# A change to a kernel

A Trainium2 kernel in raw Bass. Each change is traced through the code before it is run; then its result is given, and at the end why.

## The inputs

From the reference program:

~~~python
D_MODEL = 1024
BATCH = 1
SEQ = 256
DEPTH = 2
GRID_W = 64
CTX_LEN = 256
HEAD_DIM = 64
MIX_W = D_MODEL
Q_BLOCK = 128
ROPE_THETA = 10000.0
DIFF_HEADS = MIX_W // 2 // (2 * HEAD_DIM)
DIFF_QK = DIFF_HEADS * 2 * HEAD_DIM
DIFF_V = DIFF_HEADS * 2 * HEAD_DIM
GQA_HEADS = MIX_W // 2 // HEAD_DIM
GQA_KV_HEADS = max(1, GQA_HEADS // 4)
GQA_GROUP = GQA_HEADS // GQA_KV_HEADS
GQA_Q = GQA_HEADS * HEAD_DIM
GQA_KV_W = GQA_KV_HEADS * HEAD_DIM
AB_Q = DIFF_QK + GQA_Q
AB_KV = DIFF_QK + DIFF_V + 2 * GQA_KV_W
AB_OUT = DIFF_V + GQA_Q
WINDOW = 128
WIN_HEADS = MIX_W // 2 // HEAD_DIM
WIN_KV_HEADS = max(1, WIN_HEADS // 4)
WIN_GROUP = WIN_HEADS // WIN_KV_HEADS
WIN_Q = WIN_HEADS * HEAD_DIM
WIN_KV_W = WIN_KV_HEADS * HEAD_DIM
NA_HEADS = MIX_W // 2 // HEAD_DIM
NA_W = NA_HEADS * HEAD_DIM
NA_ROWS_MAX = 8
NA_COLS = 16
CD_Q = WIN_Q + NA_W
CD_KV = 2 * WIN_KV_W + 2 * NA_W
CD_OUT = WIN_Q + NA_W
N_GROUPS = 4
EXPERTS_PER_GROUP = 8
TOP_K_IN_GROUP = 2
MOE_BLOCK = 128
def setup_inputs(seed=0):
    out = dict(first_inputs(seed))
    for name, value in second_inputs(seed + 1).items():
        if name != "x":
            out[name + "_2"] = value
    return out
def setup_inputs(seed=0):
    import zlib
    import numpy as np
    out = dict(_drawn_inputs(seed))
    spreads = {}
    factors = {'mod_b': 5.454,
     'diff_lambda': 7.594,
     'diff_subln_g': 52.28,
     'gqa_qk_g': 63.425,
     'cd_w_out': 4.265,
     'win_sink': 40.815,
     'na_rpb': 51.881,
     'moe_b_group': 64.0,
     'moe_b_router': 54.472,
     'attn_sinks_2': 8.0}
    for name, (base, spread) in spreads.items():
        noise = np.random.default_rng([zlib.crc32(name.encode()), seed]).standard_normal(out[name].shape)
        drawn = base * np.exp(spread * noise) if base else spread * noise
        out[name] = jnp.asarray(drawn.astype(out[name].dtype))
    for name, factor in factors.items():
        out[name] = (out[name] * factor).astype(out[name].dtype)
    return out
~~~

## The kernel

This version passes the check below. Parts that the changes do not touch are left out, as marked.

~~~python
from contextlib import ExitStack
import numpy as np
import concourse.bass as bass
from concourse import mybir
ALU = mybir.AluOpType
ACT = mybir.ActivationFunctionType
AX = mybir.AxisListType
F32 = mybir.dt.float32
I32 = mybir.dt.int32
U32 = mybir.dt.uint32
P = 128
D = 1024
KC = D // P
TS = 256
HD = 64
DEPTH = 2
NE = 32
CAP = 64
# ... lines 19 to 24 left out
SCALE = HD ** -0.5
NEG = -1e30
LAM_INIT = 0.2
CONSTS = {}
def build_consts():
    parts, at = [], 0
# ... lines 31 to 71 left out
def program(nc, A, out):
    stack = ExitStack()
    with stack:
# ... lines 75 to 77 left out
        def sem(name):
            if name not in sems:
                sems[name] = stack.enter_context(nc.semaphore(name))
            return sems[name]
# ... lines 82 to 89 left out
        mods = sb("mods", [P, DEPTH, 6 * KC, 2])
        modb = sb("modb", [P, DEPTH, 6 * KC])
        lng = sb("lng", [P, 4, KC])
        lnb = sb("lnb", [P, 4, KC])
# ... lines 94 to 100 left out
        neglam = sb("neglam", [P, 4])
# ... lines 102 to 107 left out
        PS = stack.enter_context(nc.psum_tensor("PS", [P, 8, 512], F32))
# ... lines 109 to 117 left out
        def carve(at, *shape):
            n = int(np.prod(shape))
            v = W[:, at:at + n]
            names = "abcd"[:len(shape)]
            if len(shape) > 1:
                v = v.rearrange(f"p ({' '.join(names)}) -> p {' '.join(names)}",
                                **{names[i]: shape[i] for i in range(len(shape) - 1)})
            return v
        tiles = []
        def cols(name, w, n0, n=512):
            tiles.append((name, lambda r, n=n: r[:, 0:KC * n].rearrange("p (c n) -> p c n", c=KC),
                          w[:, n0:n0 + n].rearrange("(c p) n -> p c n", p=P)))
        def rows(name, w, k0, k=512):
# ... lines 131 to 144 stand in the diff
                for n0, n in ((0, 512), (512, 512), (1024, 256), (1280, 512), (1792, 512)):
                    cols("in1", w_in, n0, n)
            cols(f"out{l}", w_o, 0)
            cols(f"out{l}", w_o, 512)
            seg_start.append(len(tiles))
        for l in range(DEPTH):
            w = A["w_in_2"][l]
            for n0, n in ((0, 512), (512, 256), (2304, 512), (2816, 512), (3328, 512),
                          (768, 512), (1280, 512), (1792, 512)):
                cols(f"front_{l}", w, n0, n)
            for j in range(6):
                cols(f"front_{l}", w, 3840 + 512 * j)
            for br in "abc":
                rows(f"branch2_{l}", A[f"w_branch_{br}_2"][l], 0)
            cols(f"out2_{l}", A["w_out_2"][l], 0)
            cols(f"out2_{l}", A["w_out_2"][l], 512)
            for j in range(6):
                n = min(512, FFN - 512 * j)
                cols(f"ffn_gate_{l}", A["w_ffn_gate_2"][l], 512 * j, n)
                cols(f"ffn_up_{l}", A["w_ffn_up_2"][l], 512 * j, n)
            for j in range(6):
                rows(f"ffn_down_{l}", A["w_ffn_down_2"][l], 512 * j, min(512, FFN - 512 * j))
        SEG = [0, seg_start[0], seg_start[1], len(tiles)]
        def slot_of(seq):
            g = 0 if seq < SEG[1] else 1 if seq < SEG[2] else 2
            k = seq - SEG[g]
            return g, seq % RING, seq // RING + 1, k
        def loaded(slot):
# ... lines 173 to 179 stand in the diff
            def __init__(self, eng, name):
                self.eng, self.sem, self.n = eng, sem(name), 0
            def __call__(self, ins):
                self.n += 1
                ins.then_inc(self.sem, 1)
                self.eng.wait_ge(self.sem, self.n)
            def mark(self, ins):
                self.n += 1
                ins.then_inc(self.sem, 1)
# ... lines 189 to 192 left out
        def end_stage(eng, name):
            stage_count[name] = stage_count.get(name, 0) + 1
            eng.drain().then_inc(sem("stage_ended"), 1)
# ... lines 196 to 203 stand in the diff
        rpbT = carve(2048, 2, 8, TS)
        kT = carve(6144, 6, 512)
        V = carve(9216, 4, 512)
# ... lines 207 to 214 left out
        def proj_list(l):
            L = []
            def feat(tile, m, dst, n, rms=None, rope=False):
                L.append(dict(tile=tile, kind="f", m=m, dst=dst, n=n, rms=rms, rope=rope))
            def toks(tile, c0, n, dst, nt=4):
                for t in range(nt):
                    L.append(dict(tile=tile, kind="t", c0=c0, n=n, tt=t, dst=dst[:, t, 0:n], rms=None, rope=False))
# ... lines 222 to 231 left out
            elif l == 1:
# ... lines 233 to 237 left out
                toks(2, P, P, VS)
                for m in range(4):
                    feat(3, m, kT[:, m, :], 512)
# ... lines 241 to 246 stand in the diff
        kd2 = carve(3072, 2, TS)
        kraw2 = carve(3584, TS)
        va2 = carve(3840, 2, P)
# ... lines 250 to 261 left out
        def front_list():
            L = []
            def feat(tile, dst, count=4):
                for m in range(count):
                    L.append(dict(tile=tile, kind="f", c0=m * P, dst=dst[:, m, :]))
            def toks(tile, c0, n, dst):
                for t in range(2):
                    L.append(dict(tile=tile, kind="t", c0=c0, n=n, tt=t, dst=dst[:, t, :]))
# ... lines 270 to 361 left out
        def hv(T, c, buf=None):
            b = h if buf is None else buf
            return b[:, :, c, :] if T == 512 else b[:, 0, c, :]
        X = dict(xrow=carve(0, 4, D), xr=carve(4096, D), xT=carve(5120, KC, CAP), hid=carve(5632, 512),
# ... lines 366 to 369 left out
        R = {}
# ... lines 371 to 381 left out
        def att_total(s):
            u, j = len(UNITS[s]), len(comp_unit[s])
            return dict(scores=j, max=j, exp=j, probs=u, transposed=u, turned=u, pv=u, out=u)
        NORM = dict(mean=1, squared=KC, var=KC, std=1, centred=KC, scaled=KC, normed=KC)
        MIX = dict(NORM, mm=KC, gated=KC, z=KC)
        FAMILIES = {
            "projection": [("proj0", proj_total(PROJ[0])), ("proj1", proj_total(PROJ[1]))],
            "attention": [(s, att_total(s)) for s in ("att0", "att1")],
            "front": [(f"front_{l}", dict(mm=len(FRONT), evacuated=len(FRONT), doubled=1, scores=NP_, shifted=NP_, masked=NP_,
                                          exp=NP_, probs=NP_, turned=NP_, weights=NP_, pv=NP_, out=NP_, convolved=4))
                      for l in range(DEPTH)],
            "norm": [("mix0", MIX), ("moe0", dict(NORM, mm=0, gated=0, z=8)), ("mix1", MIX),
                     ("moe1", dict(NORM, mm=0, gated=0, z=4)),
                     ("mix2_0", dict(MIX, gated=0)), ("down_0", dict(NORM, mm=0, gated=0, z=KC)),
                     ("mix2_1", dict(MIX, gated=0)), ("down_1", dict(NORM, mm=0, gated=0, z=KC))],
            "branch": [(f"branch_{l}", dict(mm=24, gates=3, merged=24)) for l in range(DEPTH)],
            "ffn": [(f"ffn_{l}", dict(mm=2 * FC, silu=FC, hid=FC)) for l in range(DEPTH)],
        }
        family = {tag: f for f, L in FAMILIES.items() for tag, _ in L}
        def sig(tag, what):
            return sem(f"{family[tag]}_{what}")
        def at(tag, what, v):
            base = 0
            for t, totals in FAMILIES[family[tag]]:
                if t == tag:
                    return sig(tag, what), base + v
# ... lines 408 to 455 stand in the diff
                        pe.wait_ge(*at(tag, "squared", n_rms + 1))
                        if n_rms >= 2:
                            pe.wait_ge(*at(tag, "root", n_rms - 1))
# ... lines 459 to 461 left out
                def rotate(g):
                    nonlocal n_rope
                    if g >= 0 and L[g]["rope"]:
                        pe.wait_ge(*at(tag, "evacuated", g + 1))
# ... lines 466 to 469 left out
                        pe.matmul(PS[:, 6 + n_rope % 2, 0:TS], C("swap"), L[g]["dst"][:, 0:TS],
                                  start=True, stop=True).then_inc(sig(tag, "rotated"), 1)
                        n_rope += 1
# ... lines 473 to 484 stand in the diff
                            mm = pe.matmul(o, w[:, c, e["m"] * P:e["m"] * P + P], rhs,
# ... lines 486 to 498 stand in the diff
                end_stage(pe, "pe")
            def attention(stage):
                U, cu = UNITS[stage], comp_unit[stage]
                for i in range(len(U) + 3):
                    if i < len(U):
                        u = U[i]
                        for k, (q, kk) in enumerate(u["comps"]):
                            j = u["j0"] + k
# ... lines 507 to 510 left out
                    if 0 <= i - 2 < len(U):
# ... lines 512 to 516 left out
                        for kc in range(u["n"] // P):
                            mm = pe.transpose(PS[:, 4 + v % 2, kc * P:kc * P + P],
                                              UB["Pm"][:, u["j0"] % 4, kc * P:kc * P + P], ident)
# ... lines 520 to 553 left out
            def front(l):
                tag, U = f"front_{l}", PAIRS[l]
                w, cur = None, -1
                def dense(g):
# ... lines 558 to 561 left out
                    if g >= 2:
                        pe.wait_ge(*at(tag, "evacuated", g - 1))
# ... lines 564 to 575 left out
                for d in range(SLOTS):
                    dense(LEAD + d)
                    if d in score_at:
# ... lines 579 to 582 left out
                        if v == 8:
                            pe.wait_ge(*at(tag, "evacuated", LEAD + 10))
# ... lines 585 to 628 left out
            def moe(l):
# ... lines 630 to 642 left out
                def turn_rows(k):
                    hf, tt = divmod(k, nt)
# ... lines 645 to 671 left out
                  .then_inc(sem("orders"), 1)
# ... lines 673 to 687 left out
                with engine_loop(pe, 0, pairs) as i:
                    for s in range(2):
# ... lines 690 to 694 left out
                        loads = pe.snap(i * 16 + 16)
                        for q in (0, 1):
                            pe.wait_ge(moe_loaded(l, (r0 + 3 * s + q) % RING), loads)
                            pe.sem_inc(sem("pe_step"), 1)
                        with engine_loop(pe, 0, n) as k:
# ... lines 700 to 718 left out
                            pe.wait_ge(moe_loaded(l, (r0 + 3 * s + 2) % RING), loads)
# ... lines 720 to 731 left out
                for tt in range(nt):
                    pe.wait_ge(sem(f"mixed{l}"), tt + 1)
# ... lines 734 to 753 left out
            for l in range(DEPTH):
                front(l)
                tag = f"branch_{l}"
                for b, y in enumerate((ya2, cv2, yc2)):
# ... lines 758 to 760 left out
                    for m in range(KC):
# ... lines 762 to 767 left out
                        elif m in D_PS:
                            pe.wait_ge(*at(f"front_{l}", "evacuated", len(FRONT)))
# ... lines 770 to 778 left out
                for j in range(6):
                    nm = min(4, FC - 4 * j)
                    for part, nm_ in ((0, f"ffn_gate_{l}"), (1, f"ffn_up_{l}")):
                        w = take(nm_)
                        for m in range(nm):
# ... lines 784 to 786 left out
                            if j and part == 1:
                                pe.wait_ge(*at(tag, "hid", k - 3))
                            for c in range(KC):
                                mm = pe.matmul(PS[:, 4 * part + m, 0:TS], w[:, c, m * P:m * P + P], h[:, 0, c, :],
# ... lines 791 to 793 left out
                        release(*at(tag, "mm", g))
                for j in range(6):
# ... lines 796 to 806 left out
                    release(sem(f"down_{l}"), j + 1)
                norm(f"down_{l}", TS, lambda c: KC)
            assert taken[0] == len(tiles)
# ... lines 810 to 817 stand in the diff
                     (sinks[:, 8:24], A["attn_sinks"].to_broadcast([P, 16])),
                     (convw[:, :, :, :], A["convT"]), (carve(0, 256), A["diff_lambda"].to_broadcast([P, 256]))]
            act.dma_start(small[:, 0:16], A["cT"]).then_inc(sem("c_loaded"), 16)
            act.dma_start(cst[:, :], A["consts"]).then_inc(sem("consts_loaded"), 16)
            act.wait_ge(sem("c_loaded"), 16)
# ... lines 823 to 835 stand in the diff
            def project(tag, L, dup, rpb=False):
                if rpb:
                    act.wait_ge(sem("rpb_spread"), 16 * 7)
# ... lines 839 to 845 left out
                def root(g):
                    nonlocal n_rms
                    if g >= 0 and L[g]["rms"] is not None:
# ... lines 849 to 851 left out
                        act.activation(rs_b[:, n_rms % 2, :], PS[:, 4 + n_rms % 2, :], ACT.Sqrt, bias=C("eps_rms"))\
                           .then_inc(sig(tag, "root"), 1)
                        n_rms += 1
# ... lines 855 to 861 stand in the diff
                        act.wait_ge(*at(tag, "evacuated", g + 1))
                        act.activation(sq_b[:, n_sq % 2, :], e["dst"], ACT.Square).then_inc(sig(tag, "squared"), 1)
                        n_sq += 1
# ... lines 865 to 870 left out
                else:
                    act.wait_ge(*at(tag, "evacuated", len(L)))
                for kv in range(2):
                    for i in range(2):
                        act.activation(kd[halves(i), kv, 0:n], kr[halves(kv), 0:n], ACT.Copy)
                end_stage(act, "act")
            def attention(stage):
                U, cu = UNITS[stage], comp_unit[stage]
                B = att_bufs(ATT)
                for i in range(len(U) + 3):
                    if i < len(U):
                        u = U[i]
                        for j in range(u["j0"], u["j1"]):
# ... lines 884 to 887 left out
                            if u["sink"] is not None:
                                act.activation(small[:, 24 + j % 8:25 + j % 8], u["sink"], ACT.Exp,
                                               bias=small[:, 8 + j % 8:9 + j % 8])
# ... lines 891 to 907 left out
            def front(l):
                tag, U = f"front_{l}", PAIRS[l]
                def evacuate(g):
# ... lines 911 to 913 left out
                    act.activation(e["dst"], PS[:, D_PS[g % 2], 0:n], ACT.Copy).then_inc(sig(tag, "evacuated"), 1)
                for g in range(LEAD):
                    evacuate(g)
                    if g == 4:
                        act.wait_ge(*at(tag, "evacuated", 5))
                        for kv in range(2):
                            for i in range(2):
                                ins = act.activation(kd2[halves(i), kv, :], kraw2[halves(kv), :], ACT.Copy)
                        ins.then_inc(sig(tag, "doubled"), 1)
                for d in range(SLOTS):
# ... lines 924 to 932 left out
                    if d in value_at:
                        v = value_at[d]
                        act.wait_ge(*at(tag, "pv", v + 1))
                        act.activation(U[v]["out"], PS[:, V_PS[v % 2], 0:P], ACT.Copy).then_inc(sig(tag, "out"), 1)
                    if d in score_at:
# ... lines 938 to 943 left out
                        for i in range(2):
                            p = Sm2[:, v % 2, i, 0:n]
                            ins = act.activation(p, p, ACT.Exp, bias=small[:, 8 + b + i:9 + b + i], scale=SCALE,
                                                 accum_out=small[:, 16 + b + i:17 + b + i])
                        ins.then_inc(sig(tag, "exp"), 1)
# ... lines 949 to 956 left out
            def gated(tag, l, T):
                act.wait_ge(sem("router_cleared"), l + 1)
                act.dma_start(wgr[:, :, 0:4], A["wgT"][:, l]).then_inc(sem("router_weights"), 16)
                act.dma_start(wgr[:, :, 4:36], A["wrT"][:, l]).then_inc(sem("router_weights"), 16)
                act.dma_start(bgr[:, :], A["bgr"][l:l + 1, :].to_broadcast([P, 36])).then_inc(sem("router_weights"), 16)
                for g in range(KC):
# ... lines 963 to 965 left out
                    for s in range(T // TS):
                        ins = act.activation(carve(13824 + (g % 2) * 512 + s * TS, TS), PS[:, g, s * TS:s * TS + TS],
                                             ACT.Copy, scale=mods[:, l, 2 * KC + g, s:s + 1])
                    ins.then_inc(sig(tag, "gated"), 1)
            def norm(tag, T, gain, bias, last=True):
# ... lines 971 to 980 left out
                act.activation(carve(14848, T), PS[:, 1, 0:T], ACT.Sqrt, bias=C("eps_ln")).then_inc(sig(tag, "std"), 1)
# ... lines 982 to 987 left out
            def moe(l):
# ... lines 989 to 993 left out
                act.activation(X["LT"][:, 0:T], PS[:, 2, 0:T], ACT.Copy).then_inc(sem("logit_rows_copied"), 1)
                r1 = 0 if l == 0 else 8
                for k in range(2 * nt):
                    hf, tt = divmod(k, nt)
# ... lines 998 to 1009 left out
                act.dma_start(X["xr"][0:CAP, :], Xd[0:CAP, :]).then_inc(sem(f"xr_landed{l}"), 16)
# ... lines 1011 to 1013 left out
                act.dma_start(X["xr"][0:CAP, :], Xd[CAP:2 * CAP, :]).then_inc(sem(f"xr_landed{l}"), 16)
                pairs = act.value_load(np_i[0:1, 0:1], min_val=1, max_val=NE // 2)
                with engine_loop(act, 0, pairs) as i:
                    for s in range(2):
                        n = act.value_load(tab_i[0:1, bass.ds(i * 2 + s + NI, 1)], min_val=1, max_val=8)
                        b0 = act.value_load(tab_i[0:1, bass.ds(i * 2 + s + BI + 1, 1)], min_val=0, max_val=NBLK - 1)
                        with engine_loop(act, 0, n) as k:
# ... lines 1021 to 1024 left out
                            act.activation(X["sil"][CAP:P, :], PS[0:CAP, 2, :], ACT.Silu).then_inc(sem(f"silu{l}"), 1)
# ... lines 1026 to 1034 left out
                            act.activation(X["ysb"], PS[:, 6, :], ACT.Copy).then_inc(sem(f"y_copied{l}"), 1)
                            act.wait_ge(sem(f"y_copied{l}"), j2)
                            act.sem_inc(sem("act_step"), 1)
                            for h2 in range(2):
                                act.dma_start(Yd[bass.ds(b0 * CAP + k * CAP, CAP), h2 * 512:h2 * 512 + 512],
                                              X["ysb"][h2 * CAP:h2 * CAP + CAP, :]).then_inc(sem(f"y_stored{l}"), 16)
# ... lines 1041 to 1055 left out
            project("proj1", PROJ[1], (kraw, kT[:, 4:6, :], 512), rpb=True)
            attention("att1")
            gated("mix1", 1, TS)
            norm("mix1", TS, lng[:, 2, :], lnb[:, 2, :], last=False)
            moe(1)
            for l in range(DEPTH):
                front(l)
                tag = f"branch_{l}"
                act.wait_ge(*at(f"front_{l}", "evacuated", len(FRONT)))
# ... lines 1065 to 1075 left out
            act.dma_start(out, h[:, 0]).then_inc(sem("out_stored"), 16)
            act.wait_ge(sem("out_stored"), 16)
        @block.vector
        def _(dve):
# ... lines 1080 to 1115 stand in the diff
                        dve.wait_ge(*at(tag, "normed", c + 1))
                    for s in range(T // TS):
                        ins = dve.tensor_scalar(a[:, s, c, :], h[:, s, c, :], mods[:, l, (shift + 1) * KC + c, s:s + 1],
# ... lines 1119 to 1129 stand in the diff
                        dve.scalar_tensor_tensor(out=e["dst"], in0=e["dst"], scalar=qkg[:, e["rms"]:e["rms"] + 1],
                                                 in1=rs_b[:, n_rms % 2, :], op0=ALU.mult, op1=ALU.mult)\
                           .then_inc(sig(tag, "normed"), 1)
                        n_rms += 1
                    if e["rope"]:
                        d = e["dst"][:, 0:TS]
                        b = rp_b[:, n_rope % 2, :]
                        dve.wait_ge(*at(tag, "rotated", n_rope + 1))
                        dve.tensor_tensor(b, PS[:, 6 + n_rope % 2, 0:TS], C("sin"), ALU.mult)
# ... lines 1139 to 1144 stand in the diff
                S8 = lambda base, j: small[:, base + j % 8:base + j % 8 + 1]
                for i in range(len(U) + 1):
                    if stage == "att0" and i % 4 == 0 and 0 < i // 4 < 13:
                        copy_mod_row(1, i // 4 - 1)
                    if stage == "att0" and i % 4 == 2 and i > 4:
                        take_mod_tile(1, (i - 6) // 4)
                    if i < len(U):
                        u = U[i]
                        n = u["n"]
                        for j in range(u["j0"], u["j1"]):
# ... lines 1155 to 1165 left out
                            got_max = link.mark(dve.tensor_reduce(S8(0, j), src, AX.X, ALU.max))
                    if i >= 1:
                        pu = U[i - 1]
                        for j in range(pu["j0"], pu["j1"]):
# ... lines 1170 to 1173 left out
                    if i < len(U):
                        link.wait(got_max)
                        for j in range(u["j0"], u["j1"]):
# ... lines 1177 to 1181 left out
                    if i >= 1:
                        link.wait(got_sum)
                        n, j = pu["n"], pu["j0"]
# ... lines 1185 to 1187 left out
                        else:
                            scaled = link.mark(dve.tensor_scalar(S8(40, j + 1), S8(32, j + 1), neglam[:, 0:1], None, ALU.mult))
                            done = link.mark(dve.tensor_scalar(p, p, S8(32, j), None, ALU.mult))
                            link.wait(done)
                            dve.scalar_tensor_tensor(out=p, in0=B["Pm"][:, (j + 1) % 4, 0:n], scalar=S8(40, j + 1), in1=p,
# ... lines 1193 to 1199 stand in the diff
                def finish(v):
                    u, b = U[v], 2 * (v % 2)
                    dve.wait_ge(*at(tag, "exp", v + 1))
                    total, inverse = small[:, 16 + b:18 + b], small[:, 32 + b:34 + b]
# ... lines 1204 to 1206 left out
                    for i in range(2):
                        p = Sm2[:, v % 2, i, 0:u["n"]]
                        ins = dve.tensor_scalar(p, p, inverse[:, i:i + 1], None, ALU.mult)
                    ins.then_inc(sig(tag, "probs"), 1)
                for d in range(SLOTS + 1):
                    if d in score_at:
# ... lines 1213 to 1218 left out
                        for i in range(2):
                            ins = dve.scalar_tensor_tensor(out=Sm2[:, v % 2, i, 0:n], in0=u["mask"], scalar=u["slope"][i],
                                                           in1=PS[:, S_PS[i], 0:n], op0=ALU.mult, op1=ALU.add)
                        ins.then_inc(sig(tag, "shifted"), 1)
# ... lines 1223 to 1234 left out
                    if 24 <= d < 28:
                        m = d - 24
                        if m == 0:
                            dve.wait_ge(*at(tag, "evacuated", LEAD + 22))
# ... lines 1239 to 1269 left out
            def norm(tag, T):
# ... lines 1271 to 1274 left out
                for c in range(KC):
                    dve.tensor_tensor(hv(T, c), hv(T, c), o, ALU.subtract).then_inc(sig(tag, "centred"), 1)
# ... lines 1277 to 1283 left out
            def moe(l):
# ... lines 1285 to 1295 left out
                dve.tensor_tensor(ge, G, over4, ALU.subtract).then_inc(sem("group_max"), 1)
# ... lines 1297 to 1301 left out
                for t in range(nt):
                    ins = dve.tensor_tensor(R["em"][:, t, :].rearrange("p (g e) -> p g e", g=4),
# ... lines 1304 to 1306 left out
                for t in range(nt):
                    ins = dve.max(R["emx"][:, t, :], R["em"][:, t, :])
                link(ins)
                for t in range(nt):
                    ins = dve.max_index(eidx[:, t, :], R["emx"][:, t, :], R["em"][:, t, :])
# ... lines 1312 to 1315 left out
                for k in range(2):
                    ins = dve.tensor_tensor(A2[:, k], C("iota")[:, 0:NE].unsqueeze(1).to_broadcast([P, nt, NE]),
# ... lines 1318 to 1323 left out
                ins = dve.tensor_copy(pre[:, 0, :], both[:, 0, :])
                for t in range(1, nt - 1):
                    link(ins)
                    ins = dve.tensor_tensor(pre[:, t, :], pre[:, t - 1, :], both[:, t, :], ALU.add)
                ins.then_inc(sem("earlier_tiles"), 1)
# ... lines 1329 to 1335 left out
                dve.wait_ge(sem("orders"), l + 1)
# ... lines 1337 to 1350 left out
                SL = PS[:, 1, 0:NE * nt].rearrange("p (t e) -> p t e", e=NE)
                for k in range(2):
                    ins = dve.tensor_tensor(R["tmp"][:, k, 0:nt, :], A2[:, k], SL, ALU.mult)
                link(ins)
                for k in range(2):
                    ins = dve.tensor_reduce(R["dd"][:, k, 0:nt], R["tmp"][:, k, 0:nt, :], AX.X, ALU.add)
# ... lines 1357 to 1383 left out
                for tt in range(nt):
                    b = tt
                    dve.wait_ge(sem(f"y_gathered{l}_{tt}"), 32)
                    link(dve.tensor_scalar(X["y1"][:, b, :], X["y1"][:, b, :], w12[:, 0, tt:tt + 1], None, ALU.mult))
                    dve.scalar_tensor_tensor(out=X["y1"][:, b, :], in0=X["y2"][:, b, :], scalar=w12[:, 1, tt:tt + 1],
                                             in1=X["y1"][:, b, :], op0=ALU.mult, op1=ALU.add).then_inc(sem(f"mixed{l}"), 1)
# ... lines 1390 to 1454 left out
        def _(pool):
            link = Chain(pool, "pool_link")
            def idle(n):
                for _ in range(n):
                    end_stage(pool, "pool")
            def moe(l):
# ... lines 1461 to 1468 left out
                for tt in range(nt):
                    for k in range(2):
                        pool.indirect_dma_start(out=Xd[0:NBLK * CAP, :],
                                                out_offset=bass.IndirectOffsetOnAxis(ap=dest_i[:, k, tt:tt + 1], axis=0),
                                                in_=X["xrow"][:, tt, :], in_offset=None).then_inc(sem(f"x_scattered{l}"), 16)
                end_stage(pool, "pool")
                pool.wait_ge(sem("y_all"), l + 1)
                for tt in range(nt):
                    for k, y in enumerate((X["y1"], X["y2"])):
                        pool.indirect_dma_start(out=y[:, tt, :], out_offset=None, in_=Yd[0:NBLK * CAP, :],
# ... lines 1479 to 1485 stand in the diff
            for b in range(13):
                pool.dma_start(Xd[b * 256:b * 256 + 256, :].rearrange("(p r) n -> p r n", p=P),
                               zeros.unsqueeze(1).to_broadcast([P, 2, D])).then_inc(sem("blocks_zeroed"), 16)
            for b in range(NBLK * CAP // 256):
                pool.dma_start(Yd[b * 256:b * 256 + 256, :].rearrange("(p r) n -> p r n", p=P),
                               zeros.unsqueeze(1).to_broadcast([P, 2, D])).then_inc(sem("outs_zeroed"), 16)
            pool.wait_ge(sem("blocks_zeroed"), 16 * 13)
            moe(0)
            idle(2)
            moe(1)
            idle(2 * 2)
        @block.sync
        def _(sp):
            def load(seq):
                g, slot, n, k = slot_of(seq)
                name, view, src = tiles[seq]
                sp.dma_start(view(ring[:, slot, :]), src).then_inc(loaded(slot), 16)
            def expert(l, s, e, r0):
                for k, w in enumerate(("moe_w1", "moe_w3", "moe_w2")):
                    c = 4 if k == 2 else KC
                    if isinstance(e, int):
                        src = A[w][l, e].rearrange("(c p) n -> p c n", c=c)
                    else:
                        src = A[w][l, bass.ds(e, 1)].rearrange("a (c p) n -> p (a c) n", c=c)
                    yield k, ring[:, (r0 + 3 * s + k) % RING, :].rearrange("p (c n) -> p c n", c=c), src
            sp.wait_ge(sem("c_loaded"), 16)
            for g in range(3):
                for seq in range(SEG[g], SEG[g + 1]):
                    k = seq - SEG[g]
                    if g == 0 and k >= RING:
                        sp.wait_ge(*used[seq - RING])
# ... lines 1517 to 1526 left out
                    elif g > 0:
                        sp.wait_ge(*used[seq - RING])
                    load(seq)
                if g < 2:
                    l, r0 = g, SEG[g + 1] % RING
                    for seq in range(SEG[g + 1] - RING, SEG[g + 1]):
                        sp.wait_ge(*used[seq])
                    sp.wait_ge(sem("routed"), l + 1)
                    pairs = sp.value_load(np_i[0:1, 0:1], min_val=1, max_val=NE // 2)
                    with engine_loop(sp, 0, pairs) as i:
                        for s in range(2):
# ... lines 1538 to 1540 left out
                            for k, dst, src in expert(l, s, e, r0):
                                what = "w2_done" if k == 2 else "w13_done"
                                sp.wait_ge(sem(f"{what}{l}"), done)
                                sp.dma_start(dst, src).then_inc(moe_loaded(l, (r0 + 3 * s + k) % RING), 16)
# ... lines 1545 to 1584 left out
~~~

## The check

Each version is built for the chip and then run in the instruction-level simulator with its race detector on. The run must end, and the outputs must be finite and agree with the reference within bounds. A version can fail by a data race, a semaphore race, a deadlock, NaN or inf, wrong values, a read of memory that it has not written, or a refusal by the build. The simulator fills memory that was never written with NaN and refuses most reads of bytes that still belong to an earlier tile.

## Change 1, to the kernel above

~~~diff
--- before.py
+++ after.py
@@ -131,14 +131,16 @@
             c = k // P
             tiles.append((name, lambda r, c=c: r[:, 0:c * D].rearrange("p (c n) -> p c n", c=c),
                           w[k0:k0 + k, :].rearrange("(c p) n -> p c n", p=P)))
-        for j in range(12):
+        for j in range(4):
             cols("mod0", A["mod_w"][0], 512 * j)
         seg_start = []
         for l in range(DEPTH):
             w_in, w_o = (A["ab_w_in"][0], A["ab_w_out"][0]) if l == 0 else (A["cd_w_in"][0], A["cd_w_out"][0])
             if l == 0:
-                for n0, n in ((0, 512), (512, 512), (1024, 512), (1536, 512), (2048, 256)):
+                for i, (n0, n) in enumerate(((0, 512), (512, 512), (1024, 512), (1536, 512), (2048, 256))):
                     cols("in0", w_in, n0, n)
+                    for j in range(4 + 2 * i, min(6 + 2 * i, 12)):
+                        cols("mod0", A["mod_w"][0], 512 * j)
                 for j in range(12):
                     cols("mod1", A["mod_w"][1], 512 * j)
             else:
@@ -173,7 +175,7 @@
             return sem(f"tile_loaded_{slot}")
         def moe_loaded(l, slot):
             return sem(f"expert_tile_loaded_{l}_{slot}")
-        used = []
+        used = {}
         def engine_loop(eng, start, end):
             return nc.Fori(start, end, engines=[eng.engine], hint_back_edge=True)
         class Chain:
@@ -196,8 +198,10 @@
             eng.wait_ge(sem("stage_ended"), 4 * stage_count[name])
         mrow = carve(4096, 2, 512)
         cc = carve(5120, KC, 32)
-        MODS_PS = [PS[:, 0, 0:96], PS[:, 7, 0:8]]
-        ROW_PS = [[PS[:, 2, :], PS[:, 3, :]], [PS[:, 7, :], PS[:, 7, :]]]
+        def row_bank(l, j):
+            return PS[:, 7 if l else 3 if j >= 4 else 2 + j % 2, :]
+        def mods_bank(l, j):
+            return PS[:, 7, 0:8] if l else PS[:, 3, 0:8] if j >= 4 else PS[:, 4 + j % 2, 0:8]
         block = stack.enter_context(nc.Block())
         qT = carve(0, 8, 512)
         q1T = carve(0, 8, TS)
@@ -241,6 +245,7 @@
                 toks(4, 0, 512, V)
             return L
         PROJ = [proj_list(0), proj_list(1)]
+        BANKS = dict(proj0=3, proj1=4)
         qa2 = carve(0, 4, TS)
         qc2 = carve(1024, 4, TS)
         kc2 = carve(2048, 4, TS)
@@ -408,48 +413,49 @@
                 base += totals[what]
         @block.tensor
         def _(pe):
-            taken = [0]
+            taken, held = [0], []
             def take(name):
                 seq = taken[0]
                 assert tiles[seq][0] == name, (tiles[seq][0], name)
-                assert len(used) == seq
+                held.append(seq)
                 g, slot, n, _ = slot_of(seq)
                 pe.wait_ge(loaded(slot), 16 * n)
                 taken[0] += 1
                 return tiles[seq][1](ring[:, slot, :])
-            def release(s, v):
-                used.append((s, v))
+            def release(s, v, newest=False):
+                used[held.pop(-1 if newest else 0)] = (s, v)
             pe.wait_ge(sem("cc_cleared"), 1)
             pe.wait_ge(sem("silu_c"), 1)
             def modulation_rows(l, j):
                 w = take(f"mod{l}")
-                if l == 0 and j >= 2:
+                if l == 0 and 2 <= j < 4:
                     pe.wait_ge(sem("mod_row_copied"), j - 1)
-                if l == 1 and j >= 1:
-                    pe.wait_ge(sem("mod_taken"), j)
+                if l or j >= 4:
+                    pe.wait_ge(sem("mod_taken"), 12 * l + j)
                 for c in range(KC):
                     g = 32 * (c % 4)
-                    mm = pe.matmul(ROW_PS[l][j % 2][g:g + 32, :], cc[:, c, :], w[:, c, :], start=(c < 4), stop=(c >= 4),
+                    mm = pe.matmul(row_bank(l, j)[g:g + 32, :], cc[:, c, :], w[:, c, :], start=(c < 4), stop=(c >= 4),
                                    skip_group_check=True)
                 mm.then_inc(sem("mod_rows"), 1)
-                release(sem("mod_rows"), 12 * l + j + 1)
+                release(sem("mod_rows"), 12 * l + j + 1, newest=True)
             def modulation_turn(l, j):
                 pe.wait_ge(sem("mod_row_copied"), 12 * l + j + 1)
-                j0 = 4 * j if l == 0 else 0
+                if l == 0 and 2 <= j < 4:
+                    pe.wait_ge(sem("mod_taken"), j - 1)
                 for m in range(4):
-                    mm = pe.matmul(MODS_PS[l][:, (j0 + m) * 2:(j0 + m) * 2 + 2], mrow[:, j % 2, m * P:m * P + P],
+                    mm = pe.matmul(mods_bank(l, j)[:, 2 * m:2 * m + 2], mrow[:, j % 2, m * P:m * P + P],
                                    C("pick_side"), start=True, stop=True)
                 mm.then_inc(sem("mods_mm"), 1)
             pe.wait_ge(sem("consts_loaded"), 16)
-            for j in range(12):
+            for j in range(4):
                 modulation_rows(0, j)
                 if j:
                     modulation_turn(0, j - 1)
-            modulation_turn(0, 11)
-            end_stage(pe, "pe")
+            modulation_turn(0, 3)
             def project(tag, L, tile_name, x, wide):
                 n_rms = n_rope = 0
                 w, cur = None, -1
+                banks = BANKS[tag]
                 def stats(g):
                     nonlocal n_rms
                     if g >= 0 and L[g]["rms"] is not None:
@@ -473,12 +479,14 @@
                 for g, e in enumerate(L):
                     if e["tile"] != cur:
                         w, cur = take(tile_name), e["tile"]
-                    if g >= 4:
-                        pe.wait_ge(*at(tag, "evacuated", g - 3))
+                    if g >= banks:
+                        pe.wait_ge(*at(tag, "evacuated", g - banks + 1))
                     for c in range(KC):
+                        if tag == "proj0" and g == 0:
+                            pe.wait_ge(sem("first_a_ready"), c + 1)
                         if e["kind"] == "f":
                             T = e["n"]
-                            o = PS[:, g % 4, 0:T]
+                            o = PS[:, g % banks, 0:T]
                             rhs = x[:, :, c, :] if T == 512 else x[:, 0, c, :]
                             if T == 512:
                                 o = o.rearrange("p (s t) -> p s t", s=2)
@@ -486,13 +494,17 @@
                                            start=(c == 0), stop=(c == KC - 1))
                         else:
                             tt = e["tt"]
-                            mm = pe.matmul(PS[:, g % 4, 0:e["n"]], x[:, tt // 2, c, (tt % 2) * P:(tt % 2) * P + P],
+                            mm = pe.matmul(PS[:, g % banks, 0:e["n"]], x[:, tt // 2, c, (tt % 2) * P:(tt % 2) * P + P],
                                            w[:, c, e["c0"]:e["c0"] + e["n"]], start=(c == 0), stop=(c == KC - 1))
                     mm.then_inc(sig(tag, "mm"), 1)
                     if g + 1 == len(L) or L[g + 1]["tile"] != cur:
                         release(*at(tag, "mm", g + 1))
                     stats(g - 1)
                     rotate(g - 2)
+                    if tag == "proj0" and g % 2 == 1 and g < 16:
+                        modulation_rows(0, 4 + g // 2)
+                    if tag == "proj0" and g % 2 == 0 and 2 <= g < 18:
+                        modulation_turn(0, 3 + g // 2)
                 stats(len(L) - 1)
                 rotate(len(L) - 2)
                 rotate(len(L) - 1)
@@ -810,8 +822,8 @@
         @block.scalar
         def _(act):
             link = Chain(act, "act_link")
-            loads = [(h[:, 0], A["xT"]), (h[:, 1], A["ctxT"]),
-                     (modb[:, :, :], A["mod_bT"]), (lng[:, :, :], A["ln_gT"]), (lnb[:, :, :], A["ln_bT"]),
+            first = [(h[:, 0], A["xT"]), (h[:, 1], A["ctxT"]), (modb[:, :, :], A["mod_bT"])]
+            loads = [(lng[:, :, :], A["ln_gT"]), (lnb[:, :, :], A["ln_bT"]),
                      (lng2[:, :, :], A["ln_g2T"]), (lnb2[:, :, :], A["ln_b2T"]), (subg[:, :], A["sublnT"]),
                      (qkg[0:HD, :], A["qkgT"]), (qkg[HD:P, :], A["qkgT"]),
                      (sinks[:, 0:8], A["win_sink"].to_broadcast([P, 8])),
@@ -823,13 +835,14 @@
             act.wait_ge(sem("cc_cleared"), 1)
             act.activation(cc[:, :, 0:2], small[:, 0:16].rearrange("p (c s) -> p c s", s=2), ACT.Silu)\
                .then_inc(sem("silu_c"), 1)
+            for o, i in first:
+                act.dma_start(o, i).then_inc(sem("first_params"), 16)
             for o, i in loads:
                 act.dma_start(o, i).then_inc(sem("params"), 16)
             act.wait_ge(sem("params"), 16 * len(loads))
             act.wait_ge(sem("consts_loaded"), 16)
             act.wait_ge(sem("lam_dot"), 1)
             act.activation(neglam[:, 1:3], neglam[:, 1:3], ACT.Exp).then_inc(sem("lam_exp"), 1)
-            end_stage(act, "act")
             for dr in range(7):
                 act.dma_start(Bd[dr], bass.AP(A["na_rpb"].tensor, (dr + 4) * 31 + 15, [[465, 8], [-1, 64], [1, 64]]))\
                    .then_inc(sem("rpb_spread"), 16)
@@ -855,7 +868,7 @@
                 n_sq = 0
                 for g, e in enumerate(L):
                     act.wait_ge(*at(tag, "mm", g + 1))
-                    act.activation(e["dst"], PS[:, g % 4, 0:e["n"]], ACT.Copy).then_inc(sig(tag, "evacuated"), 1)
+                    act.activation(e["dst"], PS[:, g % BANKS[tag], 0:e["n"]], ACT.Copy).then_inc(sig(tag, "evacuated"), 1)
                     if e["rms"] is not None:
                         if n_sq >= 2:
                             act.wait_ge(*at(tag, "stat", n_sq - 1))
@@ -1080,36 +1093,28 @@
             link = Chain(dve, "dve_link")
             dve.memset(cc[:, :, :], 0.0).then_inc(sem("cc_cleared"), 1)
             dve.wait_ge(sem("consts_loaded"), 16)
-            dve.wait_ge(sem("params"), 16 * 14)
-            lv = carve(0, 4, HD)
-            link(dve.tensor_tensor(carve(256, 2, HD), lv[:, 0:4:2, :], lv[:, 1:4:2, :], ALU.mult))
-            dve.tensor_reduce(neglam[:, 1:3], carve(256, 2, HD), AX.X, ALU.add).then_inc(sem("lam_dot"), 1)
-            dve.wait_ge(sem("lam_exp"), 1)
-            link(dve.tensor_tensor(neglam[:, 3:4], neglam[:, 2:3], neglam[:, 1:2], ALU.subtract))
-            link(dve.tensor_scalar(neglam[:, 0:1], neglam[:, 3:4], -LAM_INIT, None, ALU.add))
+            dve.wait_ge(sem("first_params"), 48)
             def take_mod_tile(l, j):
                 dve.wait_ge(sem("mods_mm"), 12 * l + j + 1)
-                dve.tensor_tensor(mods[:, l, 4 * j:4 * j + 4, :], MODS_PS[l].rearrange("p (j s) -> p j s", s=2),
-                                  modb[:, l, 4 * j:4 * j + 4].unsqueeze(2).to_broadcast([P, 4, 2]), ALU.add)\
-                   .then_inc(sem("mod_taken"), 1)
-            def take_mods(l):
-                if l == 0:
-                    dve.wait_ge(sem("mods_mm"), 12)
-                    link(dve.tensor_tensor(mods[:, l, :, :], MODS_PS[l].rearrange("p (j s) -> p j s", s=2),
-                                           modb[:, l, :].unsqueeze(2).to_broadcast([P, 48, 2]), ALU.add))
+                part = mods_bank(l, j).rearrange("p (j s) -> p j s", s=2)
+                bias = modb[:, l, 4 * j:4 * j + 4].unsqueeze(2).to_broadcast([P, 4, 2])
+                o = mods[:, l, 4 * j:4 * j + 4, :]
+                if j // 2 in (1, 4):
+                    ins = dve.scalar_tensor_tensor(out=o, in0=part, scalar=1.0, in1=bias, op0=ALU.add, op1=ALU.add)
                 else:
-                    dve.wait_ge(sem("mod_taken"), 12)
-                for k in (1, 4):
-                    link(dve.tensor_scalar(mods[:, l, k * KC:k * KC + KC, :], mods[:, l, k * KC:k * KC + KC, :],
-                                           1.0, None, ALU.add))
+                    ins = dve.tensor_tensor(o, part, bias, ALU.add)
+                ins.then_inc(sem("mod_taken"), 1)
             def copy_mod_row(l, j):
                 dve.wait_ge(sem("mod_rows"), 12 * l + j + 1)
                 if j >= 2:
                     dve.wait_ge(sem("mods_mm"), 12 * l + j - 1)
-                dve.tensor_copy(mrow[:, j % 2, :], ROW_PS[l][j % 2]).then_inc(sem("mod_row_copied"), 1)
-            for j in range(12):
+                dve.tensor_copy(mrow[:, j % 2, :], row_bank(l, j)).then_inc(sem("mod_row_copied"), 1)
+            for j in range(4):
                 copy_mod_row(0, j)
-            take_mods(0)
+                if j:
+                    take_mod_tile(0, j - 1)
+            take_mod_tile(0, 3)
+            dve.wait_ge(sem("mod_taken"), 4)
             def modulate(l, shift, T, tag=None):
                 for c in range(KC):
                     if tag:
@@ -1119,11 +1124,21 @@
                                                 mods[:, l, shift * KC + c, s:s + 1], ALU.mult, ALU.add)
                     if shift == 3:
                         ins.then_inc(sem("a_ready"), 1)
+                    elif l == 0:
+                        ins.then_inc(sem("first_a_ready"), 1)
             modulate(0, 0, 512)
-            end_stage(dve, "dve")
+            dve.wait_ge(sem("params"), 16 * 11)
+            lv = carve(0, 4, HD)
+            link(dve.tensor_tensor(carve(256, 2, HD), lv[:, 0:4:2, :], lv[:, 1:4:2, :], ALU.mult))
+            dve.tensor_reduce(neglam[:, 1:3], carve(256, 2, HD), AX.X, ALU.add).then_inc(sem("lam_dot"), 1)
+            dve.wait_ge(sem("lam_exp"), 1)
+            link(dve.tensor_tensor(neglam[:, 3:4], neglam[:, 2:3], neglam[:, 1:2], ALU.subtract))
+            link(dve.tensor_scalar(neglam[:, 0:1], neglam[:, 3:4], -LAM_INIT, None, ALU.add))
             def project(tag, L):
                 n_rms = n_rope = 0
                 for g, e in enumerate(L):
+                    if tag == "proj0" and g % 2 == 0 and g < 16:
+                        copy_mod_row(0, 4 + g // 2)
                     if e["rms"] is not None:
                         dve.wait_ge(*at(tag, "root", n_rms + 1))
                         link(dve.reciprocal(rs_b[:, n_rms % 2, :], rs_b[:, n_rms % 2, :]))
@@ -1139,6 +1154,8 @@
                         link(dve.tensor_tensor(d, d, C("cos"), ALU.mult))
                         dve.tensor_tensor(d, d, b, ALU.add).then_inc(sig(tag, "roped"), 1)
                         n_rope += 1
+                    if tag == "proj0" and g % 2 == 0 and g < 16:
+                        take_mod_tile(0, 4 + g // 2)
             def attention(stage):
                 U = UNITS[stage]
                 B = att_bufs(ATT)
@@ -1193,7 +1210,7 @@
                                                      op0=ALU.mult, op1=ALU.add).then_inc(sig(stage, "probs"), 1)
                 if stage == "att0":
                     take_mod_tile(1, 11)
-                    take_mods(1)
+                    dve.wait_ge(sem("mod_taken"), 24)
                 end_stage(dve, "dve")
             def front(l):
                 tag, U = f"front_{l}", PAIRS[l]
@@ -1479,7 +1496,7 @@
                                                 in_offset=bass.IndirectOffsetOnAxis(ap=dest_i[:, k, tt:tt + 1], axis=0))\
                             .then_inc(sem(f"y_gathered{l}_{tt}"), 16)
                 end_stage(pool, "pool")
-            idle(4)
+            idle(3)
             zeros = carve(11776, D)
             pool.memset(zeros, 0.0).then_inc(sem("zero_rows"), 1)
             pool.wait_ge(sem("zero_rows"), 1)
~~~

### Trace

1. Hunks in order.
   - Tile list: four `mod0` tiles first, the other eight interleaved after `in0` tiles.
   - `used` becomes a dict.
   - `row_bank` and `mods_bank` replace the lists.
   - `BANKS` gives proj0 three banks.
   - PE: `held`, `release(newest)`, new `mod_taken` waits, four leading rows, an `end_stage` removed, `first_a_ready` waits, rows and turns inside proj0.
   - ACT: `first_params` split off `params`, an `end_stage` removed, evacuation by `g % BANKS[tag]`.
   - DVE: per-tile take with +1 fused, lambda work moved after `modulate`, an `end_stage` removed, copies and takes inside `project`.
   - Pool: `idle(4)` becomes `idle(3)`.

2. Stage counts. PE, ACT and DVE each lose one `end_stage`, and Pool loses one through `idle(3)`. `wait_ge(stage_ended, 4 * stage_count)` still matches 4 per stage.

3. Leading rows.
   - Row banks for j=0..3 are 2,3,2,3. Rows 2 and 3 wait `mod_row_copied` 1 and 2.
   - Turn banks are 4,5,4,5. Turns 2 and 3 wait `mod_taken` 1 and 2.
   - DVE runs copy0, copy1, take0, copy2, take1, copy3, take2, take3. PE runs rows0, rows1, turn0, rows2, turn1, rows3, turn2, turn3.
   - copy3 needs `mod_rows` 4 and `mods_mm` 2. turn1 precedes rows3, and rows3 needs only copied 2. turn2 needs copied 3 and taken 1, both earlier on DVE. No cycle.
   - Each `mrow` slot is rewritten only after `mods_mm >= j-1`, so turn j-2 has finished.

4. Values of `mods`. Four tiles of four chunks give entries 0..15, exactly shift 0 and scale 8..15 for `modulate(0, 0, 512)`. The wait `mod_taken` 4 covers DVE's read after its own writes. The +1 belongs to chunks 8..15 and 32..39, hence tiles 2,3 and 8,9; `j // 2 in (1, 4)` selects those. `scalar_tensor_tensor` has one PSUM tensor and one SBUF tensor, both [P,4,2], which is legal.

5. Parameters. Is 11 the right count? The old list held 14: five, then three, two `qkg`, two `sinks`, `convw`, lambda. Minus `h[:,0]`, `h[:,1]`, `modb` leaves 11. `first_params` is waited at its full 48. Both waits are totals, so no partial DMA count can satisfy them.

6. Lambda scratch against evacuation. `lv` is W[0:256], the products W[256:384], and `qT` is W[0:4096]. With the barrier gone, can ACT evacuate onto them early? ACT waits `lam_dot` before its Exp, and only later enters `project`. The product instruction is linked and the reduce carries `lam_dot`, so both reads are complete. The lambda DMA is covered by ACT's `params` wait.

7. PE's input without the barrier. At g=0 each c waits `first_a_ready` c+1, incremented by the second side's `tensor_scalar`. DVE is strict FIFO, so side 0 precedes it. From g=1 all eight have been waited. Later calls with l=0 use shift 3 and signal `a_ready`, so the new count is not disturbed.

8. PSUM in proj0.
   - Outputs go to `g % 3`, banks 0..2, with ACT reading the same modulo. At g=3 the wait is evacuated 1, which is item 0; at g=20 it is 18, item 17. Correct.
   - Bank 2 held rows 0 and 2, copied before turn 2 could run. The rope matmul uses 6/7. Banks 4 and 5 held turns 2 and 3, taken before `first_a_ready` can rise.
   - Bank 3 serves both rows and turns for j=4..11. rows j waits `mod_taken` j, turn j waits copied j+1, take j waits `mods_mm` j+1. Each PE write follows the preceding DVE read of that bank, so no collision and no `has_written` mix: the rows restart each quadrant with `start=(c < 4)`.

9. Tile order. Rows occur at g=1,3,...,15 with j=4..11. The list needs in0[0], m4, m5, in0[1], m6, m7, and so on. That fits if the first four `in0` tiles each carry four entries: 512/128 features, or four token tiles. The l=0 list is left out, but the widths 512,512,512,512,256 support this. `take`'s name assertion would catch otherwise.
   At g=3 the in0 tile is released (index 0) before rows 5 takes its own; at g=1 `held` is [in0, m4] and `newest=True` pops m4. Each key gets its own semaphore value. The total stays 17 before `mod1`, so SEG and ring slots are unchanged.

10. Does the interleave deadlock?
   - First trip: DVE item 0 begins with copy 4, needing `mod_rows` 5 from PE g=1; PE's rows 4 needs taken 4, already met. PE g=1 did `stats(0)` first. PE g=2 does `rotate(0)`, then turn 4 with copied 5 met. DVE ropes, then take 4 sees `mods_mm` 5. PE g=3 rows 5 needs taken 5: met.
   - Middle, g=8: `rotate(6)` needs item 6 normalised. Item 6 starts with copy 7, needing rows 7 from g=7. Item 4's take 6 needed turn 6 at g=6. Met. Then turn 7 runs, which item 6's take awaits.
   - Odd step, g=9: `rotate(7)` needs item 6 finished, whose take needed turn 7 at g=8. Met; rows 8 then needs taken 8, also item 6.
   - Last: copy 11 at item 14 follows rows 11 at g=15; take 11 follows turn 11 at g=16. The list exceeds 16 entries: 2304 columns give 4+4+4+4 plus the last tile's.
   ACT's root waits are left out; a two-deep buffer would look back to items whose PE steps precede, by the same arithmetic.

11. Ring. m4 and m5 follow in0[0] directly. Their loads wait only on tiles RING back, and the expert code indexes up to six slots, so they need nothing from a later PE step.

12. Layer 1. rows(1,j) waits `mod_taken` 12+j: 12 is met by proj0, and the rest shifts the old waits by 12. copy(1,0) and copy(1,1) overwrite `mrow` after DVE itself waited `mods_mm` 12. The final wait is 24. The removed `take_mods` links served its +1 passes, now fused.

13. Scratch overlap. `mrow` is W[4096:5120] and `cc` W[5120:5376], live during proj0. `qT` ends at 4096, `kT` starts at 6144, `V` ends at 11264. The places of `sq_b`, `rs_b`, `rp_b` and `kraw` are left out, so this remains open; `cc` already had to survive proj0 for layer 1. Later readers of `mods` tiles 4..11, such as `gated`, sit behind attention's `end_stage`.

14. Weighing. No printed line yields a fault. The riskiest new access is the shared bank 3 during proj0; `pe.wait_ge(sem("mod_taken"), 12 * l + j)` together with turn's `mod_row_copied` wait closes it. The remaining doubt is the unseen scratch placement and list lengths. The forecast is a pass.

Verdict before the run: it passes the check (chance of passing: 85 in 100).

### Result

The version passed the check.

## Why change 1 passed

A near version failed with a data race:

~~~text
PsumBankConflict: PSUM bank conflict (core 0): DVE READ(PS) and the earlier PE WRITE(PS) both use PSUM bank 4, partitions 0-31, and nothing orders them: the earlier instruction is PE instruction #31 and engine DVE is only synchronized with PE instructions through #20.
Prior Instruction I-91 :  PE Matmult out=[dt.float32@PS_set+2060:[[4096, 128], [1, 2]]] in=[dt.float32@cst_set+3520:[[3642, 128], [1, 2]], dt.float32@W_set+4864:[[15872, 128], [1, 128]]] start_tensor_calc=True stop_tensor_calc=True tile_size=(128, 128) tile_position=(0, 0) 
[cut]
~~~

From that version to this one:

~~~diff
--- before.py
+++ after.py
@@ -202,5 +202,5 @@
             return PS[:, 7 if l else 3 if j >= 4 else 2 + j % 2, :]
         def mods_bank(l, j):
-            return PS[:, 7, 0:8] if l else PS[:, 3, 0:8] if j >= 4 else PS[:, 4, 8 * j:8 * j + 8]
+            return PS[:, 7, 0:8] if l else PS[:, 3, 0:8] if j >= 4 else PS[:, 4 + j % 2, 0:8]
         block = stack.enter_context(nc.Block())
         qT = carve(0, 8, 512)
@@ -441,4 +441,6 @@
             def modulation_turn(l, j):
                 pe.wait_ge(sem("mod_row_copied"), 12 * l + j + 1)
+                if l == 0 and 2 <= j < 4:
+                    pe.wait_ge(sem("mod_taken"), j - 1)
                 for m in range(4):
                     mm = pe.matmul(mods_bank(l, j)[:, 2 * m:2 * m + 2], mrow[:, j % 2, m * P:m * P + P],
~~~

The easiest place to break was the four leading modulation turns. DVE runs `take_mod_tile(0, j - 1)` while PE may already be in turn j, so two neighbouring turns must not share a PSUM bank. `PS[:, 4 + j % 2, 0:8]` puts them in banks 4,5,4,5. Reuse after two turns is ordered by `pe.wait_ge(sem("mod_taken"), j - 1)`: turn 2 waits for one take and turn 3 for two.

The near version had `PS[:, 4, 8 * j:8 * j + 8]`, with disjoint columns but only bank 4, and no such wait. Its message names a PE write at element 2060, which is 4 × 512 + 12: bank 4, column 12, so j=1, m=2. The input at `W_set+4864` agrees: 4096 + 512 + 256, `mrow` slot 1, m=2. The DVE read is likely take 0, because its wait `mods_mm` 1 covers turn 0 only; the message does not print which read.

The rule is in the message (same bank, same partitions, unordered) and in the Trainium skill's page "PSUM — Partial Sum Buffer": the hazard is per bank × quadrant, whatever the columns. That page describes a hardware error there; neither version has been run on a chip.

The trace in hindsight. The forecast was right. Steps 3 and 8 decide it: step 3 lists banks 4,5,4,5 and the waits `mod_taken` 1 and 2. It concludes "No cycle" and clears the reuse of the `mrow` slots; that take 0 may overlap turn 1, safe only because the banks differ, is never stated. Step 14 calls bank 3 the riskiest access, while the near version broke in bank 4. Recounted, 11 parameter loads, items 0 and 17 for g=3 and g=20, 17 tiles before `mod1`, and rows 11, copy 11, turn 11 all hold. 

Steps 9, 10, 11 and 13 rested partly on left-out lines: the layer 0 list, ACT's root waits, RING and scratch placement. For these inputs the pass settles those doubts in the simulator.

To carry over. When a change lets one engine drain small matmul results while TensorE writes the next, compare them by PSUM bank and quadrant, not by column: neighbours that may overlap need different banks or quadrants, and each reuse must be ordered after its drain, for instance by a wait.
